# A change to a kernel

A Trainium2 kernel in Tile. Each change is traced through the code before it is run; then its result is given, and at the end why.

## The inputs

From the reference program:

~~~python
D_MODEL = 1024
BATCH = 1
SEQ = 1024
DEPTH = 1
N_META = 16
D_CONV = D_MODEL
CONV_WIDTH = 31
HG_HEADS = 8
HG_DK = 128
HG_DV = D_MODEL // HG_HEADS
D_HK = HG_HEADS * HG_DK
D_HV = HG_HEADS * HG_DV
CHUNK = 64
EPS = 1e-6
SPLIT_SIZES = (D_CONV, D_CONV, D_CONV, D_HK, D_HK, D_HV, D_HV, D_MODEL, D_MODEL)
D_IN = D_CONV * 3 + D_HK * 2 + D_HV * 2 + D_MODEL * 2
_first_inputs = first_inputs
_narrow_inputs = first_inputs
LEFT_CHUNKS = 8
BAND = (LEFT_CHUNKS + 1) * CHUNK
ATT_HEAD_DIM = 64
ATT_HEADS = D_MODEL // 128
ATT_WIDTH = ATT_HEADS * ATT_HEAD_DIM
REL_CLIP = 128
CONV_CH = D_MODEL // 4
CONV_K = 3
SG_WIDTH = D_MODEL // 4
SG_GROUPS = 4
SG_GROUP_DIM = SG_WIDTH // SG_GROUPS
SG_BLOCK = 128
GROUP_DIM = 64
MIX_WIDTH = ATT_WIDTH + CONV_CH + SG_WIDTH
N_GROUPS = MIX_WIDTH // GROUP_DIM
IN_WIDTH = 3 * ATT_WIDTH + 3 * CONV_CH + 2 * SG_WIDTH
D_FF = 4 * D_MODEL
_first_inputs_2 = second_inputs
_narrow_inputs_2 = second_inputs
D_MIX = D_MODEL
OFF_Q = 0
def setup_inputs(seed=0):
    out = dict(first_inputs(seed))
    for name, value in second_inputs(seed + 1).items():
        if name != "x":
            out[name + "_2"] = value
    for name, value in third_inputs(seed + 2).items():
        if name != "x":
            out[name + "_3"] = value
    return out
def setup_inputs(seed=0):
    import zlib
    import numpy as np
    out = dict(_drawn_inputs(seed))
    spreads = {}
    factors = {'rel_bias_2': 2.765}
    for name, (base, spread) in spreads.items():
        noise = np.random.default_rng([zlib.crc32(name.encode()), seed]).standard_normal(out[name].shape)
        drawn = base * np.exp(spread * noise) if base else spread * noise
        out[name] = __import__('jax').numpy.asarray(drawn.astype(out[name].dtype))
    for name, factor in factors.items():
        out[name] = (out[name] * factor).astype(out[name].dtype)
    return out
~~~

## The kernel

This version passes the check below. Parts that the changes do not touch are left out, as marked.

~~~python
from contextlib import ExitStack
import numpy as np
import concourse.bass as bass
from concourse import mybir
F32 = mybir.dt.float32
F32R = mybir.dt.float32r
I32 = mybir.dt.int32
AF = mybir.ActivationFunctionType
ALU = mybir.AluOpType
AX = mybir.AxisListType
PSUM = bass.MemoryType.PSUM
DRAM = bass.MemoryType.DRAM
T = 1024
NM = 16
TM = T + NM
KT = 8
OPS = ("P1", "P2", "P5", "P6", "P7", "P4", "P3")
HALF = 512
XA = NM + HALF
SLOT = 4 * (14 + TM)
WN = 8 * 264
WSPLIT = 4
ALPHA = 2.0 ** 0.25
T2 = ((0, HALF), (HALF, HALF))
NEG = -1e30
VEC_SIZES = (
# ... lines 27 to 31 left out
VECS = {}
NV = 0
# ... lines 34 to 36 left out
class Body:
    def __init__(self, ctx, tc, ins, out):
# ... lines 39 to 41 left out
        self.const = e(tc.tile_pool(name="const", bufs=1))
        self.wp = e(tc.tile_pool(name="wp", bufs=2))
        self.hs = e(tc.tile_pool(name="hs", bufs=8))
        self.dr = e(tc.tile_pool(name="dr", bufs=1, space=DRAM))
        self.psd = e(tc.tile_pool(name="psd", bufs=4, space=PSUM))
        self.pss = e(tc.tile_pool(name="pss", bufs=4, space=PSUM))
        self.wk = e(tc.tile_pool(name="wk", bufs=2))
        nc = self.nc
        c = self.const
        self.vecs = c.tile([128, NV], F32, name="vecs")
        self.ones = c.tile([128, 128], F32, name="ones")
        nc.vector.memset(self.ones, 1.0)
        self.eps6 = c.tile([128, 1], F32, name="eps6")
        nc.vector.memset(self.eps6, 1e-6)
        self.eps5 = c.tile([128, 1], F32, name="eps5")
        nc.vector.memset(self.eps5, 1e-5)
        self.one1 = c.tile([128, 1], F32, name="one1")
        nc.vector.memset(self.one1, 1.0)
    def phase(self, name, bufs=2):
        self.end_phase()
        self.ph = ExitStack()
        self.pw = self.ph.enter_context(self.tc.tile_pool(name="pw" + name, bufs=bufs))
        return self.pw
    def end_phase(self):
        if getattr(self, "ph", None) is not None:
            self.ph.close()
        self.ph = None
    def hp(self):
        return self.tc.high_priority(3000)
    def vec(self, name, j=None, n=1):
        o, k = VECS[name]
        if j is None:
            return self.vecs[:, o:o + k]
        return self.vecs[:, o + j:o + j + n]
    def slot(self, shape, dt=F32, name="slot"):
        return self.hs.tile(shape, dt, tag="slot", name=name)
    def halves(self, name, dt=F32):
        return [self.slot([128, KT, HALF], dt, name=f"{name}{j}") for j in range(2)]
    def wload(self, parts=1):
        ap = self.wq.pop(0)
        n = ap.shape[-1]
        raw = self.wp.tile([128, WN], F32, tag="wraw", name="wraw", bufs=1)[:, :n]
        for o in range(0, n, n // parts):
            self.nc.sync.dma_start(out=raw[:, o:o + n // parts], in_=ap[:, o:o + n // parts])
        return raw, *(self.wp.tile([128, WN], F32R, tag=tag, name=tag)[:, :n] for tag in ("whi", "wlo"))
    def wsplit(self, w, parts=range(WSPLIT)):
        n = w[0].shape[-1] // WSPLIT
        for o in parts:
            self.split(*(a[:, n * o:n * o + n] for a in w))
    def wnext(self, priority=400):
        if not self.wq:
            return
        with self.tc.high_priority(priority):
            w = self.wload()
            self.wsplit(w)
        self.wready.append(w[1:])
    def wget(self, ahead=True):
        if not self.wready:
            self.wnext()
        r = self.wready.pop(0)
        if ahead:
            self.wnext()
        return r
    def split(self, src, hi, lo):
        self.nc.scalar.copy(out=hi, in_=src)
        self.nc.vector.tensor_tensor(out=lo, in0=src, in1=hi.bitcast(F32), op=ALU.subtract)
    def mm3(self, ps, w, x, first, last):
        mm = self.nc.tensor.matmul
        mm(ps, w[0], x[0], start=first, stop=False)
        mm(ps, w[0], x[1], start=False, stop=False)
        mm(ps, w[1], x[0], start=False, stop=last)
    def psum_d(self):
        return self.psd.tile([128, 512], F32, tag="d", name="psd")
    def psum_s(self):
        return self.pss.tile([128, 512], F32, tag="s", name="pss")
    def dense(self, w, f, x, t0=0, n=HALF, kt=KT, ks=None):
        ps = self.psum_d()[:, :n]
        v = [a.rearrange("p (f k c) -> p f k c", k=kt, c=128) for a in w]
        ks = list(ks or range(kt))
        for k in ks:
            y = x(k) if callable(x) else [a[:, k] for a in x]
            self.mm3(ps, [a[:, f, k] for a in v], [a[:, t0:t0 + n] for a in y], k == ks[0], k == ks[-1])
        return ps
    def dense_tok(self, w, x, t0, n=128):
        nf = w[0].shape[-1] // 8
        ps = self.psum_d()[:n, :nf]
        if nf == 256:
            v = [a.rearrange("p (f k c) -> p k f c", k=KT, c=128) for a in w]
        else:
            v = [a.rearrange("p (k c) -> p k c", k=KT) for a in w]
        for k in range(KT):
            self.mm3(ps, [a[:, k, t0:t0 + n] for a in x], [a[:, k] for a in v], k == 0, k == KT - 1)
        return ps
    def colsum(self, src, lhsT=None):
        ps = self.psum_s()[:, :src.shape[-1]]
        self.nc.tensor.matmul(ps, self.ones if lhsT is None else lhsT, src, start=True, stop=True)
        return ps
    def rstd(self, dst, src, scale, eps):
        self.nc.scalar.activation(out=dst, in_=src, func=AF.Sqrt, scale=scale, bias=eps[:dst.shape[0]])
        self.nc.vector.reciprocal(out=dst, in_=dst)
        return dst
    def t(self, tag="t", n=512, dt=F32):
        return self.wk.tile([128, XA], dt, tag=tag, name=tag, bufs=1 if tag == "acc" else 2)[:, :n]
    def p(self, tag, n=TM, **kw):
        return self.pw.tile([128, n], F32, tag=tag, name=tag, **kw)
    def squares(self, c, scale=None, add=None):
        V, S = self.nc.vector, self.nc.scalar
        acc = None
        for k in range(KT):
            x = c(k) if callable(c) else c[:, k]
            sq = self.t("acc" if k == 0 else "t", x.shape[-1])
            kw = {} if scale is None else {"scale": scale[:, k:k + 1]}
            S.activation(out=sq, in_=x, func=AF.Square, **kw)
            if k:
                (add or V).tensor_tensor(out=acc, in0=acc, in1=sq, op=ALU.add)
            else:
                acc = sq
        return acc
    def columns(self, acc):
        n = acc.shape[-1]
        ps = self.psum_s()
        for i, t in enumerate(range(0, n, 128)):
            m = min(128, n - t)
            self.nc.tensor.matmul(ps[:m, i:i + 1], acc[:, t:t + m], self.ones[:, 0:1], start=True, stop=True)
        return ps[:, 0:i + 1]
    def row(self, col, n=None):
        n = n or 128 * col.shape[-1]
        ps = self.psum_s()[:, :n]
        for i, t in enumerate(range(0, n, 128)):
            m = min(128, n - t)
            self.nc.tensor.matmul(ps[:, t:t + m], col[:m, i:i + 1].to_broadcast([m, 128]), self.ident[:m, :m], start=True, stop=True)
        return ps
    def head_wide(self, col):
        wide = self.t("r")
        self.nc.scalar.copy(out=wide.rearrange("p (m c) -> p m c", c=64), in_=col.unsqueeze(2).to_broadcast([128, 8, 64]))
        return wide
    def head_rows(self, wide):
        ps = self.psum_s()
        for m in range(4):
            c = slice(128 * m, 128 * m + 128)
            self.nc.tensor.matmul(ps[:, c], wide[:, c], self.ident, start=True, stop=True)
        return ps
    def col(self):
        return self.wk.tile([128, 4], F32, tag="col", name="col", bufs=8)
    def split_scaled(self, src, scale, hi, lo):
        self.nc.scalar.activation(out=hi, in_=src, func=AF.Copy, scale=scale)
        self.nc.vector.scalar_tensor_tensor(out=lo, in0=src, scalar=scale, in1=hi.bitcast(F32), op0=ALU.mult, op1=ALU.subtract)
    def layernorm_T(self, c, eps, tag="t"):
        V, S = self.nc.vector, self.nc.scalar
        acc = self.t("acc")
        V.tensor_tensor(out=acc, in0=c(0), in1=c(1), op=ALU.add)
        for k in range(2, KT):
            V.tensor_tensor(out=acc, in0=acc, in1=c(k), op=ALU.add)
        mu = self.col()
        S.activation(out=mu, in_=self.columns(acc), func=AF.Copy, scale=1.0 / 1024)
        mu = self.row(mu)
        acc = self.t("acc")
        for k in range(KT):
            V.tensor_tensor(out=c(k), in0=c(k), in1=mu, op=ALU.subtract)
            sq = acc if k == 0 else self.t(tag)
            S.activation(out=sq, in_=c(k), func=AF.Square)
            if k:
                V.tensor_tensor(out=acc, in0=acc, in1=sq, op=ALU.add)
        r = self.row(self.rstd(self.col(), self.columns(acc), 1.0 / 1024, eps))
        for k in range(KT):
            V.tensor_tensor(out=c(k), in0=c(k), in1=r, op=ALU.mult)
    def split_halves(self, src, name, shape=None):
        Y = []
        for hf in range(2):
            y = [self.slot([128, KT, HALF], F32R, name=f"{name}{hf}{j}") for j in range(2)]
            for k in range(KT):
                self.split(src(hf, k), y[0][:, k], y[1][:, k])
            Y.append(y)
        return Y
    def order(self):
        i = self.i
        W = i["w_in"]
# ... lines 219 to 228 left out
        W = i["w_in_2"]
# ... lines 230 to 236 left out
    def run(self):
        nc = self.nc
        self.x0 = [self.slot([128, KT, n], name="xf") for n in (XA, HALF)]
        self.ident = self.const.tile([128, 128], F32, name="ident")
        def load(hf, u):
            n = self.x0[hf].shape[-1] // 2
            for k in range(0, KT, 4):
                t = XA * hf + n * u
                nc.sync.dma_start(out=self.x0[hf][:, k:k + 4, n * u:n * u + n], in_=self.i["xT"][:, k:k + 4, t:t + n])
        with self.hp():
            o = VECS["lb0"][0]
            nc.sync.dma_start(out=self.vecs[:, o:o + 16], in_=self.i["vecs"][:, o:o + 16])
            load(0, 0)
            nc.sync.dma_start(out=self.ident, in_=self.i["ident"])
            self.lb = self.bounds()
            self.wq, self.wready = self.order(), []
            self.w0 = self.wload(2)
            self.wready.append(self.w0[1:])
        load(0, 1)
        for j in (slice(0, o), slice(o + 16, NV)):
            nc.sync.dma_start(out=self.vecs[:, j], in_=self.i["vecs"][:, j])
        load(1, 0)
        load(1, 1)
        H = self.block1()
        self.block3(*self.block2(H))
        self.end_phase()
    def out_proj(self, Y, w_name, ks, res, alpha, post, start=None, each=None):
        V = self.nc.vector
        H, kept = [], {}
        for hf in range(2):
# ... lines 267 to 269 left out
            for p in (2, 3, 1, 0) if hf else range(4):
                w = kept[p] if p in kept else self.wget(hf == 1 or p < 3)
                if hf == 0 and p > 1:
                    kept[p] = w
                for j in range(2):
                    kt = 2 * p + j
                    xr = self.t("xr")
                    with self.hp():
                        self.nc.gpsimd.dma_start(out=xr, in_=res(hf, kt))
                    ps = self.dense(w, j, Y[hf], ks=ks)
                    with self.hp():
                        if alpha is None:
                            V.tensor_tensor(out=h[:, kt], in0=ps, in1=xr, op=ALU.add)
                        else:
                            V.scalar_tensor_tensor(out=h[:, kt], in0=xr, scalar=alpha, in1=ps, op0=ALU.mult, op1=ALU.add)
                    if each is not None:
                        each(hf, kt, h[:, kt])
                if hf == 1 and p == 2:
                    self.wnext()
            if post is not None:
                post(hf, h)
            H.append(h)
        return H
    def mlp_up(self, B, H, up, late=None):
        nc = self.nc
        V, S, PE = nc.vector, nc.scalar, nc.tensor
        self.phase("m", 4)
        hd = self.dr.tile([128, 4, 7, 4, HALF], F32, name="hd")
        def activate(dst, src=None):
            S.activation(out=dst, in_=dst if src is None else src, func=AF.Relu)
            S.activation(out=dst, in_=dst, func=AF.Square)
            return dst
        def store(p, name, src):
            nc.gpsimd.dma_start(out=hd[:, p // 4, OPS.index(name), p % 4], in_=src)
        def sums(p, b11, b12, b21, b22):
            t2, t3, t4 = (self.p("v", HALF) for _ in range(3))
            V.tensor_tensor(out=t3, in0=b22, in1=b12, op=ALU.subtract)
            V.tensor_tensor(out=b12, in0=b12, in1=b11, op=ALU.subtract)
            V.tensor_tensor(out=t2, in0=b22, in1=b12, op=ALU.subtract)
            V.tensor_tensor(out=t4, in0=b21, in1=t2, op=ALU.subtract)
            for name, x in (("P7", t3), ("P5", b12), ("P6", t2), ("P4", t4)):
                store(p, name, x)
        ws = [self.wget(), self.wget(False)]
        hid = {}
        for hf in range(2):
            if hf:
                (b11, b21), (b12, b22) = ([h[:, 4 * kh:4 * kh + 4] for kh in range(2)] for h in H)
                TT = [self.slot([128, 2, 4, HALF], F32R, name=f"T{j}") for j in range(1, 3)]
# ... lines 318 to 333 left out
            for p in range(2):
                for j in range(2):
                    ps = self.dense(ws[p], j, lambda k: [B[hf][k // 4][:, x, k % 4] for x in range(2)])
                    with self.hp():
                        h = hid[j, hf, p] = activate(self.t((("t", "r"), ("xr", "acc"))[hf][j]), ps)
                        if (j, hf) != (0, 1):
                            store(p, {(0, 0): "P1", (1, 0): "P2", (1, 1): "P3"}[j, hf], h)
# ... lines 341 to 345 left out
        NS = 14
        seq = [(n, name) for n in range(NS) for name in OPS]
        st = [{} for _ in range(NS)]
        ring = []
        def load(n):
            if n < NS:
                raw = self.wp.tile([128, WN], F32, tag="wraw", name="wraw", bufs=1)[:, :2048]
                nc.sync.dma_start(out=raw, in_=self.i[up][2 + n])
                st[n]["A"] = {(f + 1, k + 1): raw[:, 1024 * f + 512 * k:1024 * f + 512 * k + 512] for f in range(2) for k in range(2)}
        def prepare(i):
            n, name = seq[i]
            z = st[n]
            if i % 2 == 0:
                tag = ("whi", "wlo")[i // 2 % 2]
                ring.append(self.wp.tile([128, WN], F32R, tag=tag, name=tag)[:, :2048].rearrange("p (o x c) -> p o x c", o=2, x=2))
            op = z[name] = ring[-1][:, i % 2]
            A = z["A"]
            def combine(key, x, y, o, dst=None):
                z[key] = self.p("s", HALF) if dst is None else dst
                V.tensor_tensor(out=z[key], in0=x, in1=y, op=o)
# ... lines 366 to 378 left out
        def product(i):
            n, name = seq[i]
            z = st[n]
            ps = z["ps"] = self.psum_s() if i % 2 else self.psum_d()
            w, x = z[name], moving[name]
            for k in range(4):
                c = slice(128 * k, 128 * k + 128)
                self.mm3(ps, [w[:, y, c] for y in range(2)], [x[:, y, k] for y in range(2)], k == 0, k == 3)
            def add(dst, src, ps=ps):
                V.tensor_tensor(out=dst, in0=ps, in1=src, op=ALU.add)
                return dst
            with self.hp():
                if name == "P1":
                    z["P1s"] = self.t("r")
# ... lines 393 to 398 left out
                elif name == "P6":
                    z["U2"] = add(self.t("xr"), z["P1s"])
                elif name == "P7":
                    z["U3"] = add(self.t("acc"), z["U2"])
                    add(z["U2"], z["U2"], z["P5s"])
                    z["B22"] = activate(add(self.t("r"), z["U3"], z["P5s"]))
# ... lines 405 to 412 left out
        AHEAD = 6
# ... lines 414 to 421 left out
    def mlp_down(self, hd, res, alpha, down, done, tokens=False, step=None):
        nc = self.nc
        V, S = nc.vector, nc.scalar
# ... lines 425 to 428 left out
        def fetch(i):
            name, c = seq[i]
            A[i] = self.slot([128, 2, 4 * HALF], name="A")
            for j, x in enumerate(blocks[name]):
                nc.sync.dma_start(out=A[i][:, j], in_=down[c, x])
        def prepare(i):
            name, c = seq[i]
            raw = [self.p("s" if i % 2 or not i else "v", HALF) for _ in range(4)]
            for k in range(4):
                nc.gpsimd.dma_start(out=raw[k], in_=hd[:, c, OPS.index(name), k])
            x = self.slot([128, 2, 4, HALF], F32R, name="Bx")
            w = [self.wp.tile([128, WN], F32R, tag=tag, name=tag)[:, :4 * HALF] for tag in ("whi", "wlo")]
# ... lines 441 to 447 left out
            for k in range(4):
                u = slice(HALF * k, HALF * k + HALF)
                if a is not None:
                    V.tensor_tensor(out=dst[:, u], in0=a[:, u], in1=b[:, u], op=o)
# ... lines 452 to 454 left out
        def add(dst, x, y):
            V.tensor_tensor(out=dst, in0=x, in1=y, op=ALU.add)
        def residual(dst, src, hf, fh, m):
            i, j = (hf, fh) if tokens else (fh, hf)
            xr = self.t("xr")
            nc.gpsimd.dma_start(out=xr, in_=res[:, 4 * i + m, HALF * j:HALF * j + HALF])
            V.scalar_tensor_tensor(out=dst, in0=xr, scalar=alpha, in1=src, op0=ALU.mult, op1=ALU.add)
        def evacuate(name, m, ps):
            u2, c11, c22, u3 = H
# ... lines 464 to 479 left out
        def product(i):
# ... lines 481 to 486 left out
                    t = self.slot([128, 2, 4, HALF], name=f"sum{j}")
                    H.extend((t[:, 0], t[:, 1]))
            if name == "P4":
                u2, _, c22, u3 = (h[:, c] for h in H)
                add(u2, u2, c22)
                add(c22, c22, u3)
                residual(u3, u3, 0, 1, c)
                residual(c22, c22, 1, 1, c)
                residual(u2, u2, 1, 0, c)
                done(1, 1, c, c22)
            elif name in ("P5", "P3"):
                done(0, int(name == "P3"), c, H[1 if name == "P5" else 3][:, c])
            if step is not None:
                step(name, c)
            for m in range(4):
                ps = banks[name][m]
                for k in range(4):
                    if tokens:
                        a = [x[:, y, k, 128 * m:128 * m + 128] for y in range(2)]
                        b = [y[:, HALF * k:HALF * k + HALF] for y in w]
                    else:
                        a = [y[:, HALF * k + 128 * m:HALF * k + 128 * m + 128] for y in w]
                        b = [x[:, y, k] for y in range(2)]
                    self.mm3(ps, a, b, c == 0 and k == 0, c == 3 and k == 3)
                if c == 3:
                    with self.hp():
                        evacuate(name, m, ps)
        fetch(0)
        fetch(1)
        for i in range(-1, len(seq)):
            if i + 1 < len(seq):
                with self.tc.high_priority(100):
                    prepare(i + 1)
                    if i + 3 < len(seq):
                        fetch(i + 3)
            if i >= 0:
                product(i)
        self.wnext()
        u2, c11, c22, u3 = H
        return [[c11, u3], [u2, c22]]
    def block1(self):
        nc, tc = self.nc, self.tc
        V, S = nc.vector, nc.scalar
        wk = self.phase("1", 4)
        X = []
        for hf, xf in enumerate(self.x0):
            n = xf.shape[-1]
            X.append([self.slot([128, KT, n], F32R, name=f"X{hf}{j}") for j in range(2)])
            for u in (slice(u0, u0 + n // 2) for u0 in range(0, n, n // 2)):
                full, rest = divmod(n // 2, 128)
                acc, r = self.squares(xf[:, :, u]), self.col()
                first = hf == u.start == 0
                if first:
                    self.wsplit(self.w0, (0, 1))
                ps = self.columns(acc)
                self.rstd(r[:, :full], ps[:, :full], 1.0 / 1024, self.eps6)
                if rest:
                    self.rstd(r[:rest, full:full + 1], ps[:rest, full:full + 1], 1.0 / 1024, self.eps6)
                row = self.row(r, n // 2)
                for k in range(KT):
                    V.scalar_tensor_tensor(out=xf[:, k, u], in0=xf[:, k, u], scalar=self.vec("norm_g", k), in1=row,
                                           op0=ALU.mult, op1=ALU.mult)
                    self.split(xf[:, k, u], *(x[:, k, u] for x in X[hf]))
                if first:
                    self.wsplit(self.w0, (2, 3))
        ALL = ((0, 0, 0, 264), (264, 0, 264, 264), (XA, 1, 0, HALF))
        NOM = ((0, 0, NM, HALF), (HALF, 1, 0, HALF))
        lb = self.lb
        od = self.dr.tile([128, KT, T], F32, name="od")
        gates = [self.dr.tile([128, KT, T], F32, name=nm) for nm in ("mconv", "mrec")]
        CA = [self.slot([128, 4, 14 + TM], name=f"CA{j}") for j in range(2)]
        for j in range(2):
            nc.gpsimd.memset(CA[j][:, :, 0:14], 0.0)
        C = lambda hf, k: CA[k // 4][:, k % 4, HALF * hf:HALF * hf + HALF]
        sa = self.slot([128, 2304 + 1152 + 320 + 128], name="hgA")
        sb = self.slot([128, 4 * 1024 + 2], name="hgB")
        v = sa[:, 0:2304].rearrange("p (m c) -> p m c", m=9)
        kT = sa[:, 2304:3456].rearrange("p (m c) -> p m c", m=9)
        masks = sa[:, 3456:3776].bitcast(I32).rearrange("p (l c) -> p l c", l=5)
        nc.sync.dma_start(out=masks, in_=self.i["masks"])
        st = [sb[:, 128 * m:128 * m + 128] for m in range(8)] + [sa[:, 3776:]]
        ob = sb[:, 0:1024]
        attn = sb[:, 1024:2048]
        qs = [sb[:, 2048 + 1025 * j:2048 + 1025 * j + 1025] for j in range(2)]
        nc.gpsimd.memset(attn, 0.0)
        for hp in range(4):
            wf = self.wget(hp > 0)
            fs, ks = [self.p("A"), self.p("A")], []
            for d, hf, t0, n in ALL:
                for j in range(2):
                    S.activation(out=fs[j][:, d:d + n], in_=self.dense(wf, j, X[hf], t0, n), func=AF.Sigmoid)
            for j in range(2):
                h = 2 * hp + j
                f = fs[j]
                V.tensor_scalar(out=f, in0=f, scalar1=lb[:, 3, h:h + 1], scalar2=lb[:, 0, h:h + 1],
                                op0=ALU.mult, op1=ALU.add)
                k = self.p("A")
                V.tensor_scalar(out=k, in0=f, scalar1=-1.0, scalar2=1.0, op0=ALU.mult, op1=ALU.add)
                ks.append(k)
            if hp == 0:
                self.wnext(0)
            wq = self.wget()
            for j in range(2):
                for d, hf, t0, n in NOM:
                    S.activation(out=qs[j][:, 1 + d:1 + d + n], in_=self.dense(wq, j, X[hf], t0, n), func=AF.Silu)
            wi = self.wget()
            for m in range(9):
                hf, t0, n = (0, 0, NM) if m == 8 else (0, NM + 128 * m, 128) if m < 4 else (1, 128 * (m - 4), 128)
                S.copy(out=v[:n, m], in_=self.dense_tok(wi, X[hf], t0, n))
            for j in range(2):
                self.hgrn_head(2 * hp + j, fs[j], ks[j], qs[j], v[:, :, 128 * j:128 * j + 128], attn, masks, kT, st, ob, od)
            wb, wa = self.wget(), self.wget()
            for j in range(2):
                kt = 2 * hp + j
                a = CA[kt // 4][:, kt % 4]
                for d, hf, t0, n in ALL:
                    g = self.t("t", n)
                    ps = self.dense(wb, j, X[hf], t0, n)
                    with self.hp():
                        S.activation(out=g, in_=ps, func=AF.Sigmoid)
                    ps = self.dense(wa, j, X[hf], t0, n)
                    with self.hp():
                        V.tensor_tensor(out=a[:, 14 + d:14 + d + n], in0=ps, in1=g, op=ALU.mult)
                with tc.high_priority(-100000):
                    for t0, n in T2:
                        c = self.t("acc")
                        S.activation(out=c, in_=a[:, t0:t0 + n], func=AF.Identity, scale=self.vec("conv_w", 31 * kt),
                                     bias=self.vec("conv_b", kt))
                        for i in range(1, 31):
                            V.scalar_tensor_tensor(out=c if i < 30 else a[:, t0:t0 + n], in0=a[:, t0 + i:t0 + i + n],
                                                   scalar=self.vec("conv_w", 31 * kt + i), in1=c,
                                                   op0=ALU.mult, op1=ALU.add)
            for dr in gates:
                w = self.wget()
                for j in range(2):
                    for d, hf, t0, n in NOM:
                        g = self.t("t")
                        ps = self.dense(w, j, X[hf], t0, n)
                        with self.hp():
                            S.activation(out=g, in_=ps, func=AF.Sigmoid)
                        nc.gpsimd.dma_start(out=dr[:, 2 * hp + j, d:d + n], in_=g)
        O = self.halves("O")
        for p in range(4):
            w = self.wget()
            for j in range(2):
                kt = 2 * p + j
                for hf, (_, x, t0, n) in enumerate(NOM):
                    o = O[hf][:, kt]
                    nc.gpsimd.dma_start(out=o, in_=od[:, kt, HALF * hf:HALF * hf + HALF])
                    g = self.t("t")
                    ps = self.dense(w, j, X[x], t0, n)
                    with self.hp():
                        S.activation(out=g, in_=ps, func=AF.Silu)
                    V.tensor_tensor(out=o, in0=o, in1=g, op=ALU.mult)
        for hf in range(2):
            self.layernorm_T(lambda k: C(hf, k), self.eps6, "xr")
            for k in range(KT):
                S.activation(out=C(hf, k), in_=C(hf, k), func=AF.Silu, scale=self.vec("ln_g", k), bias=self.vec("ln_b", k))
        zd = self.dr.tile([128, KT, T], F32, name="zd")
        for p in range(4):
            w = self.wget()
            for j in range(2):
                for d, hf, t0, n in NOM:
                    g = self.t("t")
                    ps = self.dense(w, j, X[hf], t0, n)
                    with self.hp():
                        S.activation(out=g, in_=ps, func=AF.Silu)
                    nc.gpsimd.dma_start(out=zd[:, 2 * p + j, d:d + n], in_=g)
        def convolved():
            for hf in range(2):
                for k in range(KT):
                    g = self.t("r")
                    nc.gpsimd.dma_start(out=g, in_=zd[:, k, HALF * hf:HALF * hf + HALF])
                    c = C(hf, k)
                    V.tensor_tensor(out=c, in0=c, in1=g, op=ALU.mult)
        M = None
        for src, gate in ((lambda hf, k: O[hf][:, k], gates[1]), (C, gates[0])):
            Y = self.split_halves(src, "Y")
            first = M is None
            if first:
                M = self.halves("M")
                convolved()
            for p in range(4):
                w = self.wget()
                for j in range(2):
                    kt = 2 * p + j
                    for hf, (t0, n) in enumerate(T2):
                        g = self.t("xr")
                        with self.hp():
                            nc.gpsimd.dma_start(out=g, in_=gate[:, kt, t0:t0 + n])
                        ps = self.dense(w, j, Y[hf])
                        m = M[hf][:, kt]
                        with self.hp():
                            V.tensor_tensor(out=m if first else g, in0=ps, in1=g, op=ALU.mult)
                        if not first:
                            V.tensor_tensor(out=m, in0=m, in1=g, op=ALU.add)
        Y = self.split_halves(lambda hf, k: M[hf][:, k], "Ym")
        self.end_phase()
        gg = self.const.tile([128, 8], F32, name="gg")
        V.tensor_tensor(out=gg, in0=self.vec("final_g"), in1=self.vec("mix_g"), op=ALU.mult)
        self.x2 = self.dr.tile([128, KT, T], F32, name="x2")
        self.N = []
        H = self.out_proj(Y, "w_out", range(KT), lambda hf, kt: self.i["xT"][:, kt, NM + HALF * hf:NM + HALF * hf + HALF], None, None,
                          lambda hf: self.N.append([self.slot([128, KT, HALF], F32R, name=f"N{hf}{j}") for j in range(2)]),
                          lambda hf, kt, h: self.split_scaled(h, gg[:, kt:kt + 1], self.N[hf][0][:, kt], self.N[hf][1][:, kt]))
        self.rc, self.rb = [], []
        for hf, h in enumerate(H):
            r1, r2 = self.col(), self.col()
            self.rstd(r1, self.columns(self.squares(h)), 1.0 / 1024, self.eps6)
            V.tensor_tensor(out=r2, in0=r1, in1=self.columns(self.squares(h, self.vec("final_g"))), op=ALU.mult)
            V.tensor_tensor(out=r2, in0=r1, in1=r2, op=ALU.mult)
            self.rstd(r2, r2, 1.0 / 1024, self.eps6)
            V.tensor_tensor(out=r2, in0=r1, in1=r2, op=ALU.mult)
            self.rc.append(r2)
            rb = self.t("xr")
            S.copy(out=rb, in_=self.row(r2))
            self.rb.append(rb)
            rb = self.row(r1)
            for k in range(KT):
                V.scalar_tensor_tensor(out=h[:, k], in0=h[:, k], scalar=self.vec("final_g", k), in1=rb, op0=ALU.mult, op1=ALU.mult)
                nc.gpsimd.dma_start(out=self.x2[:, k, HALF * hf:HALF * hf + HALF], in_=h[:, k])
    def bounds(self):
        V, S = self.nc.vector, self.nc.scalar
        lb = self.const.tile([128, 4, 8], F32, name="lb")
        V.tensor_tensor(out=lb[:, 0], in0=self.vec("lb0"), in1=self.vec("lb1"), op=ALU.max)
        for j in range(2):
            V.tensor_tensor(out=lb[:, 1 + j], in0=self.vec(f"lb{j}"), in1=lb[:, 0], op=ALU.subtract)
            S.activation(out=lb[:, 1 + j], in_=lb[:, 1 + j], func=AF.Exp)
        V.tensor_tensor(out=lb[:, 2], in0=lb[:, 1], in1=lb[:, 2], op=ALU.add)
        V.reciprocal(out=lb[:, 2], in_=lb[:, 2])
        V.tensor_tensor(out=lb[:, 0], in0=lb[:, 1], in1=lb[:, 2], op=ALU.mult)
        V.tensor_scalar(out=lb[:, 3], in0=lb[:, 0], scalar1=-1.0, scalar2=1.0, op0=ALU.mult, op1=ALU.add)
        return lb
    def hgrn_head(self, h, f, k, q, v, attn, masks, kT, st, ob, od):
        nc = self.nc
        V, S, PE = nc.vector, nc.scalar, nc.tensor
        unit = lambda m: slice(NM + 128 * m, NM + 128 * m + 128)
        G, g0 = f, NM
        for lv in range(7):
            L = 1 << lv
# ... lines 727 to 729 left out
            if L < 32:
                for m in range(8):
                    PE.matmul(ps[:, 64 * m:64 * m + 64], k[:, unit(m)], sel(q)[:, m * 64 // L:(m + 1) * 64 // L],
                              start=True, stop=True)
                V.copy_predicated(out=sel(attn).rearrange("p (m n) l -> p m n l", m=8),
                                  mask=masks[:, lv].rearrange("p (n l) -> p n l", l=L).unsqueeze(1).to_broadcast([128, 8, 64 // L, L]),
                                  data=ps.rearrange("p (m n l) -> p m n l", m=8, l=L))
            else:
                for j in range(64 // L):
                    b = slice(64 * j, 64 * j + L)
                    blocks = lambda a: a.rearrange("p (m n l) -> p m n l", m=8, l=L)[b, :, j]
                    for m in range(8):
                        PE.matmul(blocks(ps)[:, m], k[:, unit(m)][:, b], sel(q)[:, m * (64 // L) + j], start=True, stop=True)
                    S.copy(out=sel(attn).rearrange("p (m n) l -> p m n l", m=8)[b, :, j], in_=blocks(ps))
            g = G[:, g0:g0 + T // L].rearrange("p (n two) -> p n two", two=2)
            V.tensor_tensor(out=sel(q), in0=sel(q), in1=g[:, :, 0:1].to_broadcast([128, n, L]), op=ALU.mult)
# ... lines 746 to 749 left out
            V.tensor_tensor(out=kv, in0=kv, in1=gk[:, :, 1:2].to_broadcast([128, n2, L]), op=ALU.mult)
            G2 = self.t("xr", n2)
            V.tensor_tensor(out=G2, in0=gk[:, :, 0], in1=gk[:, :, 1], op=ALU.mult)
            G, g0 = G2, (NM // (2 * L) if o0 == 0 else 0)
        ps = self.psum_s()
        PE.transpose(ps[:NM, :128], k[:, 0:NM], self.ident)
        S.copy(out=kT[:NM, 8], in_=ps[:NM, :128])
        for b in range(2):
            ps = self.psum_s()
            for i in range(4):
                PE.transpose(ps[:, 128 * i:128 * i + 128], k[:, unit(4 * b + i)], self.ident)
            S.copy(out=kT[:, 4 * b:4 * b + 4], in_=ps)
        ps = self.psum_s()
        PE.matmul(ps[:, :128], kT[:NM, 8], v[:NM, 8], start=True, stop=True)
        S.copy(out=st[0], in_=ps[:, :128])
        for b in range(2):
            ps = self.psum_s()
            for i in range(4):
                m = 4 * b + i
                PE.matmul(ps[:, 128 * i:128 * i + 128], kT[:, m], v[:, m], start=True, stop=True)
            for i in range(4):
                m = 4 * b + i
                V.scalar_tensor_tensor(out=st[m + 1], in0=st[m], scalar=G[:, m:m + 1],
                                       in1=ps[:, 128 * i:128 * i + 128], op0=ALU.mult, op1=ALU.add)
        for b in range(2):
            ps = self.psum_s()
            for i in range(4):
                m = 4 * b + i
                c = slice(128 * m + (i == 0), 128 * m + 128)
                o = ps[:, c.start - 512 * b - 1:c.stop - 512 * b - 1]
                PE.matmul(o, v[:, m], attn[:, c], start=True, stop=False)
                PE.matmul(o, st[m], q[:, c], start=False, stop=True)
            PE.matmul(ps[:, 511:512], st[4 * b + 4], q[:, 512 * b + 512:512 * b + 513], start=True, stop=True)
            o = ob[:, 512 * b:512 * b + 512]
            S.copy(out=o, in_=ps)
            sq = self.t("r")
            S.activation(out=sq, in_=ps, func=AF.Square)
            r = self.rstd(self.t("r"), self.colsum(sq), 1.0 / 128, self.eps6)
            V.scalar_tensor_tensor(out=o, in0=o, scalar=self.vec("gnorm_g", h), in1=r, op0=ALU.mult, op1=ALU.mult)
            nc.gpsimd.dma_start(out=od[:, h, 512 * b:512 * b + 512], in_=o)
    def block2(self, _):
        nc, tc = self.nc, self.tc
        V, S, PE = nc.vector, nc.scalar, nc.tensor
        N = self.N
        wk = self.phase("2", 2)
        rb, rc = self.rb, self.rc
        sgw = self.t("acc").rearrange("p (g t) -> p g t", g=4)
        nc.sync.dma_start(out=sgw, in_=self.i["sg_w"])
        tril = wk.tile([128, 128], F32, name="tril", bufs=1)
        nc.sync.dma_start(out=tril, in_=self.i["tri"])
        V.tensor_tensor(out=sgw, in0=sgw, in1=tril.unsqueeze(1).to_broadcast([128, 4, 128]), op=ALU.mult)
        vt = self.slot([128, 8, 512], name="vt")
        ws = [self.wget(), self.wget()]
        for hf in range(2):
            for p in range(2):
                for m in range(4 * hf, 4 * hf + 4):
                    ps = self.dense_tok(ws[p], N[hf], 128 * (m % 4))
                    with self.hp():
                        S.copy(out=vt[:, m, 256 * p:256 * p + 256], in_=ps)
        for m in range(8):
            S.activation(out=vt[:, m], in_=vt[:, m], func=AF.Copy, scale=rc[m // 4][:, m % 4:m % 4 + 1])
        blk = wk.tile([128, 2], F32, name="blk", bufs=1)
        V.memset(blk, 0.0)
# ... lines 813 to 816 left out
        def project(i):
            w = self.wget()
            for hf in range(2):
                for j in range(2):
                    ps = self.dense(w, j, N[hf])
                    hi, lo = (qk[i % 2][:, j, x, HALF * hf:HALF * hf + HALF] for x in range(2))
                    a = self.t("t")
                    V.scalar_tensor_tensor(out=a, in0=ps, scalar=0.125 if j == 0 else 1.0, in1=rb[hf], op0=ALU.mult, op1=ALU.mult)
                    self.split(a, hi, lo)
                    yield
        def scores(i, e, m, bias, ss):
            nk = min(m + 1, 5)
            c0, b0, n = 128 * (m + 1 - nk), 128 * (5 - nk), 128 * nk
            rows = slice(64 * e, 64 * e + 64)
            ql = [qk[i % 2][rows, 0, x, 128 * m:128 * m + 128] for x in range(2)]
            s = self.p("sc", 640)
            st = self.p("st", 3, bufs=4)
            step = n if n <= 512 else n // 2
            for o in range(0, n, step):
# ... lines 836 to 838 left out
                with self.tc.high_priority(500):
                    V.tensor_tensor_reduce(out=s[:, o:o + step], in0=ps[:, :step], in1=bias[:, b0 + o:b0 + o + step], scale=1.0,
                                           scalar=st[:, 1:2] if o else NEG, op0=ALU.add, op1=ALU.max,
                                           accum_out=st[:, 0:1] if o + step == n else st[:, 1:2])
# ... lines 843 to 922 left out
        bs = wk.tile([128, 8, 6], F32, name="bs", bufs=1)
        mv = wk.tile([128, 8, 2], F32, name="mv", bufs=1)
# ... lines 925 to 938 left out
        gr = wk.tile([128, 8, 4], F32, name="gr", bufs=1)
# ... lines 940 to 974 left out
        Z = []
        for hf in range(2):
# ... lines 977 to 1007 left out
        res = self.dr.tile([128, KT, T], F32, name="res")
        B = []
        def post(hf, h):
            r = self.row(self.rstd(self.col(), self.columns(self.squares(h)), 1.0 / 1024, self.eps6))
            B.append([self.slot([128, 2, 4, HALF], F32R, name=f"B{hf}{j}") for j in range(2)])
            for k in range(KT):
                V.scalar_tensor_tensor(out=h[:, k], in0=h[:, k], scalar=self.vec("mlp_g", k), in1=r, op0=ALU.mult, op1=ALU.mult)
                b = B[hf][k // 4]
                self.split(h[:, k], b[:, 0, k % 4], b[:, 1, k % 4])
        Hn = self.out_proj(Z, "w_out_2", (0, 1, 2, 3, 6, 7, 4, 5), lambda hf, kt: self.x2[:, kt, HALF * hf:HALF * hf + HALF], None, post,
                          each=lambda hf, kt, h: nc.gpsimd.dma_start(out=res[:, kt, HALF * hf:HALF * hf + HALF], in_=h))
        self.x3 = self.dr.tile([128, KT, T], F32, name="x3")
        g = self.vec("fin2_g")
        squares, tiles = {}, []
        def operand(hf, kt, h):
            if len(self.N) == hf:
                self.N.append([self.slot([128, KT, HALF], F32R, name=f"N{hf}{j}") for j in range(2)])
            self.split_scaled(h, g[:, kt:kt + 1], self.N[hf][0][:, kt], self.N[hf][1][:, kt])
        def done(hf, fh, m, h):
            first = hf not in squares
            if first:
                squares[hf] = self.t("r" if hf else "acc")
            sq = squares[hf] if first else self.t("t")
            S.activation(out=sq, in_=h, func=AF.Square)
            if not first:
                V.tensor_tensor(out=squares[hf], in0=squares[hf], in1=sq, op=ALU.add)
            if (hf, fh) == (1, 0):
                operand(hf, m, h)
            else:
                tiles.append((hf, 4 * fh + m, h))
        def step(name, c):
            if name == "P3" and c > 1:
                for x in [x for x in tiles if c == 3 or x[0] == 0]:
                    operand(*x)
                    tiles.remove(x)
        H = self.mlp_down(self.mlp_up(B, Hn, "w_up_2"), res, 1.0, self.i["w_down_2"], done, step=step)
        self.rc, self.rb = [], []
        def scale(hf):
            r = self.rstd(self.col(), self.columns(squares[hf]), 1.0 / 1024, self.eps6)
            rb = self.t("r")
            S.copy(out=rb, in_=self.row(r))
            self.rc.append(r)
            self.rb.append(rb)
        def store(hf):
            for k in range(KT):
                h = H[hf][k // 4][:, k % 4]
                V.scalar_tensor_tensor(out=h, in0=h, scalar=g[:, k:k + 1], in1=self.rb[hf], op0=ALU.mult, op1=ALU.mult)
            for k in range(0, KT, 4):
                nc.gpsimd.dma_start(out=self.x3[:, k:k + 4, HALF * hf:HALF * hf + HALF], in_=H[hf][k // 4])
        return scale, store
    def block3(self, scale, store):
        nc, tc = self.nc, self.tc
        V, S, PE = nc.vector, nc.scalar, nc.tensor
        X, rb, rc = self.N, self.rb, self.rc
        wk = self.phase("3", 2)
        one = lambda name, shape: wk.tile(shape, F32, name=name, bufs=1)
# ... lines 1064 to 1069 left out
        for hf in range(2):
# ... lines 1071 to 1084 left out
        for hf in range(2):
# ... lines 1086 to 1092 left out
        V.tensor_scalar(out=c3(lf), in0=gt[:, :, 4:8], scalar1=-1.0, scalar2=None, op0=ALU.mult)
        V.tensor_tensor(out=c3(l2), in0=gt[:, :, 4:8], in1=c3(lf), op=ALU.min)
        S.activation(out=l2, in_=l2, func=AF.Exp)
        S.activation(out=l2, in_=l2, func=AF.Ln, bias=self.one1)
        V.tensor_scalar_min(out=c3(lf), in0=gt[:, :, 4:8], scalar1=0.0)
        V.tensor_tensor(out=lf, in0=lf, in1=l2, op=ALU.subtract)
# ... lines 1099 to 1101 left out
        S.copy(out=a, in_=ps[:, :32])
        V.tensor_tensor(out=c3(b), in0=gt[:, :, 0:4], in1=c3(a), op=ALU.subtract)
# ... lines 1104 to 1107 left out
        S.copy(out=rows, in_=ps[:32, 0:256].rearrange("p (j t) -> p j t", j=2))
        cm = one("cm", [32, 128])
        V.tensor_tensor_scan(out=cm, data0=rows[:, 0], data1=rows[:, 0], initial=-3.0e38, op0=ALU.max, op1=ALU.max)
# ... lines 1111 to 1114 left out
        S.copy(out=r1[:, 0:2], in_=ps[:1, 0:64].rearrange("p (j t) -> p j t", j=2))
        V.tensor_tensor(out=r1[:, 1], in0=r1[:, 0], in1=r1[:, 1], op=ALU.add)
# ... lines 1117 to 1120 left out
        V.tensor_copy(out=r1[:, 3, 4:32], in_=r1[:, 2, 0:28])
        V.tensor_tensor(out=r1[:, 4], in0=r1[:, 0], in1=r1[:, 3], op=ALU.add)
        V.tensor_tensor(out=r1[:, 4], in0=r1[:, 4], in1=r1[:, 2], op=ALU.subtract)
        S.activation(out=r1[:, 4], in_=r1[:, 4], func=AF.Exp)
        V.tensor_tensor(out=r1[:, 5], in0=r1[:, 0], in1=r1[:, 2], op=ALU.subtract)
# ... lines 1126 to 1128 left out
        S.copy(out=bc, in_=ps[:, :96].rearrange("p (j t) -> p j t", j=3))
# ... lines 1130 to 1132 left out
        V.tensor_tensor(out=mx, in0=ps[:, 0:32], in1=bc[:, 0], op=ALU.max)
        V.tensor_tensor(out=si, in0=bc[:, 0], in1=mx, op=ALU.subtract)
        S.activation(out=si, in_=si, func=AF.Exp)
        V.tensor_tensor(out=em, in0=a, in1=mx, op=ALU.add)
        S.activation(out=em, in_=em, func=AF.Exp, scale=-1.0)
        V.tensor_tensor(out=we, in0=b, in1=bc[:, 2], op=ALU.add)
        S.activation(out=we, in_=we, func=AF.Exp)
        ps = self.psum_s()
        PE.transpose(ps[:32, 0:128], mx, self.ident)
        R = one("R", [32, 128])
        S.activation(out=R, in_=ps[:32, 0:128], func=AF.Copy, scale=-1.0)
# ... lines 1144 to 1263 left out
        Z = []
        for hf in range(2):
# ... lines 1266 to 1270 left out
        B = []
        res = self.dr.tile([128, 8, 1024], F32, name="res")
        def post(hf, h):
            self.layernorm_T(lambda k: h[:, k], self.eps5)
            B.append([self.slot([128, 2, 4, HALF], F32R, name=f"B{hf}{j}") for j in range(2)])
            for k in range(KT):
                S.activation(out=h[:, k], in_=h[:, k], func=AF.Identity, scale=self.vec("ln1_g", k), bias=self.vec("ln1_b", k))
                b = B[hf][k // 4]
                self.split(h[:, k], b[:, 0, k % 4], b[:, 1, k % 4])
        H = self.out_proj(Z, "w_out_3", (4, 5, 6, 7, 0, 1, 2, 3), lambda hf, kt: self.x3[:, kt, HALF * hf:HALF * hf + HALF], ALPHA, post)
        def turn(hf):
            for m in range(4):
                for fh in range(2):
                    ps = self.psum_s()
                    for k in range(4):
                        PE.transpose(ps[:, 128 * k:128 * k + 128], H[hf][:, 4 * fh + k, 128 * m:128 * m + 128], self.ident)
                    t = self.t("acc" if m % 3 == 2 else "xr")
                    (V.tensor_copy if hf and fh else S.copy)(out=t, in_=ps)
                    nc.gpsimd.dma_start(out=res[:, 4 * hf + m, HALF * fh:HALF * fh + HALF], in_=t)
        turn(0)
        hd = self.mlp_up(B, H, "w_ff1_3", lambda: turn(1))
        gb = self.wp.tile([128, WN], F32, tag="wraw", name="ln2", bufs=1)[:, :2048].rearrange("p (j c) -> p j c", j=2)
        nc.sync.dma_start(out=gb, in_=self.i["ln2"])
        bs, mv = self.p("bs", 8 * 12, bufs=1).rearrange("p (c h s) -> p c h s", c=8, h=2), self.p("mv", 8 * 3, bufs=1).rearrange("p (c s) -> p c s", c=8)
        tiles = {}
# ... lines 1296 to 1315 left out
def pairs(w, nf=2):
    k, n = w.shape
    kt = 16 // nf
    return np.ascontiguousarray(
        w.reshape(k // (128 * kt), kt, 128, n // (128 * nf), nf, 128).transpose(0, 3, 2, 4, 1, 5).reshape(-1, 128, 2048))
def cols(v):
    return v.reshape(-1, 128).T
def layout(d):
# ... lines 1324 to 1369 left out
    for lv in range(5):
        L = 1 << lv
# ... lines 1372 to 1377 left out
def kernel(**inputs):
# ... lines 1379 to 1383 left out
    aps = {n[3:-5]: nc.dram_tensor(n, v.shape, mybir.dt.from_np(v.dtype), kind="ExternalInput").ap() for n, v in arrays.items()}
    out = nc.dram_tensor("out_0_dram", (128, 8, 1024), F32, kind="ExternalOutput").ap()
# ... lines 1386 to 1392 left out
~~~

## The check

Each version is built for the chip and then run in the instruction-level simulator with its race detector on. The run must end, and the outputs must be finite and agree with the reference within bounds. A version can fail by a data race, a semaphore race, a deadlock, NaN or inf, wrong values, a read of memory that it has not written, or a refusal by the build. The simulator fills memory that was never written with NaN and refuses most reads of bytes that still belong to an earlier tile. Tile gives a tile its slot at its first write; tiles of one tag take their slots in the order in which the code first writes them, while other ready work may be reordered; a deadlock over slots is found when the kernel is built.

## Change 1, to the kernel above

~~~diff
--- before.py
+++ after.py
@@ -144,16 +144,16 @@
         return self.wk.tile([128, XA], dt, tag=tag, name=tag, bufs=1 if tag == "acc" else 2)[:, :n]
     def p(self, tag, n=TM, **kw):
         return self.pw.tile([128, n], F32, tag=tag, name=tag, **kw)
-    def squares(self, c, scale=None, add=None):
+    def squares(self, c, scale=None, tag="acc"):
         V, S = self.nc.vector, self.nc.scalar
         acc = None
         for k in range(KT):
             x = c(k) if callable(c) else c[:, k]
-            sq = self.t("acc" if k == 0 else "t", x.shape[-1])
+            sq = self.t(tag if k == 0 else "t", x.shape[-1])
             kw = {} if scale is None else {"scale": scale[:, k:k + 1]}
             S.activation(out=sq, in_=x, func=AF.Square, **kw)
             if k:
-                (add or V).tensor_tensor(out=acc, in0=acc, in1=sq, op=ALU.add)
+                V.tensor_tensor(out=acc, in0=acc, in1=sq, op=ALU.add)
             else:
                 acc = sq
         return acc
@@ -529,13 +529,14 @@
         V, S = nc.vector, nc.scalar
         wk = self.phase("1", 4)
         X = []
-        for hf, xf in enumerate(self.x0):
+        def normed(hf):
+            xf = self.x0[hf]
             n = xf.shape[-1]
             X.append([self.slot([128, KT, n], F32R, name=f"X{hf}{j}") for j in range(2)])
-            for u in (slice(u0, u0 + n // 2) for u0 in range(0, n, n // 2)):
+            for i, u in enumerate(slice(u0, u0 + n // 2) for u0 in range(0, n, n // 2)):
                 full, rest = divmod(n // 2, 128)
-                acc, r = self.squares(xf[:, :, u]), self.col()
-                first = hf == u.start == 0
+                acc, r = self.squares(xf[:, :, u], tag=("r", "xr")[i]), self.col()
+                first = hf == i == 0
                 if first:
                     self.wsplit(self.w0, (0, 1))
                 ps = self.columns(acc)
@@ -558,23 +559,46 @@
         for j in range(2):
             nc.gpsimd.memset(CA[j][:, :, 0:14], 0.0)
         C = lambda hf, k: CA[k // 4][:, k % 4, HALF * hf:HALF * hf + HALF]
-        sa = self.slot([128, 2304 + 1152 + 320 + 128], name="hgA")
-        sb = self.slot([128, 4 * 1024 + 2], name="hgB")
-        v = sa[:, 0:2304].rearrange("p (m c) -> p m c", m=9)
-        kT = sa[:, 2304:3456].rearrange("p (m c) -> p m c", m=9)
-        masks = sa[:, 3456:3776].bitcast(I32).rearrange("p (l c) -> p l c", l=5)
-        nc.sync.dma_start(out=masks, in_=self.i["masks"])
-        st = [sb[:, 128 * m:128 * m + 128] for m in range(8)] + [sa[:, 3776:]]
-        ob = sb[:, 0:1024]
-        attn = sb[:, 1024:2048]
-        qs = [sb[:, 2048 + 1025 * j:2048 + 1025 * j + 1025] for j in range(2)]
-        nc.gpsimd.memset(attn, 0.0)
         for hp in range(4):
-            wf = self.wget(hp > 0)
             fs, ks = [self.p("A"), self.p("A")], []
-            for d, hf, t0, n in ALL:
+            def forget(x):
+                for d, hf, t0, n in ALL:
+                    for j in range(2):
+                        if hf == x:
+                            S.activation(out=fs[j][:, d:d + n], in_=self.dense(wf, j, X[hf], t0, n), func=AF.Sigmoid)
+            def query(x):
+                d, hf, t0, n = NOM[x]
                 for j in range(2):
-                    S.activation(out=fs[j][:, d:d + n], in_=self.dense(wf, j, X[hf], t0, n), func=AF.Sigmoid)
+                    S.activation(out=qs[j][:, 1 + d:1 + d + n], in_=self.dense(wq, j, X[hf], t0, n), func=AF.Silu)
+            if hp == 0:
+                wf = self.wget(False)
+                normed(0)
+                sb = self.slot([128, 4 * 1024 + 2], name="hgB")
+                qs = [sb[:, 2048 + 1025 * j:2048 + 1025 * j + 1025] for j in range(2)]
+                self.wnext(0)
+                forget(0)
+                wq = self.wget(False)
+                query(0)
+                normed(1)
+                sa = self.slot([128, 2304 + 1152 + 320 + 128], name="hgA")
+                v = sa[:, 0:2304].rearrange("p (m c) -> p m c", m=9)
+                kT = sa[:, 2304:3456].rearrange("p (m c) -> p m c", m=9)
+                masks = sa[:, 3456:3776].bitcast(I32).rearrange("p (l c) -> p l c", l=5)
+                nc.sync.dma_start(out=masks, in_=self.i["masks"])
+                st = [sb[:, 128 * m:128 * m + 128] for m in range(8)] + [sa[:, 3776:]]
+                ob = sb[:, 0:1024]
+                attn = sb[:, 1024:2048]
+                nc.gpsimd.memset(attn, 0.0)
+                forget(1)
+                self.wnext()
+                query(1)
+            else:
+                wf = self.wget()
+                forget(0)
+                forget(1)
+                wq = self.wget()
+                query(0)
+                query(1)
             for j in range(2):
                 h = 2 * hp + j
                 f = fs[j]
@@ -583,12 +607,6 @@
                 k = self.p("A")
                 V.tensor_scalar(out=k, in0=f, scalar1=-1.0, scalar2=1.0, op0=ALU.mult, op1=ALU.add)
                 ks.append(k)
-            if hp == 0:
-                self.wnext(0)
-            wq = self.wget()
-            for j in range(2):
-                for d, hf, t0, n in NOM:
-                    S.activation(out=qs[j][:, 1 + d:1 + d + n], in_=self.dense(wq, j, X[hf], t0, n), func=AF.Silu)
             wi = self.wget()
             for m in range(9):
                 hf, t0, n = (0, 0, NM) if m == 8 else (0, NM + 128 * m, 128) if m < 4 else (1, 128 * (m - 4), 128)
~~~

### Trace

1. The diff, hunk by hunk.
 - `squares`: parameter `add` becomes `tag="acc"`. The first square goes to `self.t(tag)`, and the sums are always on VectorE.
 - Normalisation loop: becomes `normed(hf)`. The accumulator tag is `("r", "xr")[i]`, and `first` is `hf == i == 0`.
 - The `sa`/`sb` block moves into the `hp == 0` branch, `sb` before `normed(1)` and `sa` after it. `CA` stays ahead and so now precedes `X`.
 - `forget(x)` and `query(x)` wrap the two projections. At `hp == 0` they run half by half, with `wget(False)`, `wnext(0)`, `wget(False)`, `wnext()`.
 - The old `wq` block after the `ks` loop is removed.

2. Is every call of `squares` still legal? The printed callers pass `xf[:, :, u], tag=...`, `h`, and `h, self.vec("final_g")`; none passes `add`. Omitted parts cannot be checked here. Among the printed calls the signature fits.

3. Accumulator tags. `t` gives tags other than "acc" two buffers of XA = 528 columns; the widths here are 264 and 256. `normed(0)` takes one "r" and one "xr", and `normed(1)` takes one more of each. Each is read by its own adds and by the matmuls of `columns(acc)`, and by nothing later. The next "r" and "xr" are in `hgrn_head`, later in code, so their slots can be released first. The remaining squares use "t", distinct from the accumulator, so `acc` is not overwritten by its own addends.

4. The shapes in `normed`. For hf 0, n = 528 and the halves are 0:264 and 264:528: full = 2, rest = 8. `columns` writes columns 0, 1 on 128 partitions and column 2 on 8. The two `rstd` calls read `ps[:, :2]` and `ps[:8, 2:3]`, and `row(r, 264)` reads `col[:8, 2:3]`. For hf 1 the halves are 256 wide, full = 2, rest = 0. `first` is true only for hf 0, i 0, the same trip as `hf == u.start == 0`. Nothing unwritten is read.

5. Slots of tag "slot", 8 of them, by first write in the new order:
 - xf0 and xf1 take 1 and 2, from the DMAs in `run`.
 - CA0 and CA1 take 3 and 4, from the memsets.
 - X00 and X01 take 5 and 6, in `normed(0)`.
 - `sb` takes 7, first written by the Silu of `query(0)`.
 - X10 takes 8, in `normed(1)`.
 - X11 is the ninth and needs a release: the last readers of xf0 are the `self.split(xf[:, k, u], ...)` calls of `normed(0)`, which need only X00 and X01.
 - `sa` is the tenth and needs xf1, whose last readers are the splits of `normed(1)`, all ahead of the masks DMA in code.

 Live afterwards: four X, two CA, `sa`, `sb`, exactly 8.

6. Could the order make a cycle? X10 must come after `sb`'s first write. That write needs X00, X01, w0 and w1, and none of these needs X10. `sa`'s first write, `nc.sync.dma_start(out=masks, ...)`, waits for `normed(1)`, which needs xf1 loaded, X10 and X11. The xf1 loads are traced in `run` before `block1`, and the w1 load precedes the masks in code. A weight load queued behind the masks on that queue is w2, which `normed(1)` does not use. No edge points back.

7. Weight tiles. `wready` starts as `[w0[1:]]`. `wf = self.wget(False)` pops w0 before it is written, but only as views; `normed(0)` then runs `wsplit(self.w0, (0, 1))` and `(2, 3)`, all four parts, before `forget(0)` reads them. `wnext(0)` puts w1 in the second whi/wlo pair; its raw tile, bufs=1, waits for w0's splits. `wget(False)` pops w1 as `wq`.

8. Is w0 still held when w2 asks for its slot? `forget(1)` reads w0, and it stands before `self.wnext()`. w2's writes therefore wait on matmuls traced earlier, which need X10, X11 and PSUM only. `query(1)` still reads w1, which is untouched. Next `wi = self.wget()` pops w2 and loads w3 over w1, after `query(1)`. The sequence w0 = wf, w1 = wq, w2 = wi is the old one, so no weight is matched to the wrong projection.

9. For hp 1 to 3: `wget()` pops wf and loads wq ahead; `forget(0)` and `forget(1)` read wf; then `wget()` pops wq and loads wi into wf's pair, after both reads. The `ks` arithmetic, now behind `query`, reads `fs` and no weight.

10. Coverage. `forget(0)` writes columns 0:264 and 264:528 of `fs`, and `forget(1)` writes 528:1040 = TM. The test `if hf == x` precedes `X[hf]`, so `X[1]` is not indexed before it exists. `query(0)` writes qs columns 1:513 and `query(1)` 513:1025. Column 0 of `qs` is written neither before nor after; the printed output matmuls begin at `128 * m + (i == 0)`, and the definition of `sel` in `hgrn_head` is left out and unchanged.

11. Does the late `nc.gpsimd.memset(attn, 0.0)` touch queries already written? `attn` is `sb[:, 1024:2048]` and `qs` starts at 2048, ending at 4098. No overlap. The memset precedes `hgrn_head`'s first `copy_predicated`, with the dependency tracked on the tile.

12. Names. `wf`, `wq` and `qs` are block1 locals read through closures after assignment. `v`, `kT`, `masks`, `st`, `ob`, `attn` are assigned on trip 0 and persist. `forget` and `query` are redefined each trip with that trip's `fs`. The later `first = M is None` no longer shares a name with the normalisation.

13. PSUM and engines. `dense` still takes psd tiles of 4, each evacuated in `forget` and `query` by one ScalarE activation; `columns` and `row` use pss. In the changed lines GPSIMD gets only an SBUF memset, which matters since the Trainium skill gives it no PSUM access. VectorE's `scalar_tensor_tensor` with `in1=row` has one PSUM tensor, within the one-PSUM-input limit. Pool sizes do not grow.

14. Weighing: no printed line yields a fault. The riskiest access is X11 taking xf0's slot while xf1 is still live, with `sa` next; it is closed by xf0's readers all lying in `normed(0)` and by `sa` being written after `normed(1)`. Second is w2 over w0, closed by `forget(1)` preceding `self.wnext()`. The remaining doubt lies in omitted lines, such as an unseen `add=` caller. The forecast is a pass.

Verdict before the run: it passes the check (chance of passing: 90 in 100).

### Result

The version passed the check.

## Why change 1 passed

A near version deadlocked:

~~~text
DeadlockException: Deadlock detected!
Tile wraw_664 (needed by I-665, InstDMACopy from kernel.py::85) is waiting for a slot of tag 'wraw' (without tag= or offset=, a tile's tag is its name) of pool 'wp' (bufs=1); all of that tag's slots are held by wraw_594.
Tile whi_596 (needed by I-598, InstTensorCopy from kernel.py::106) is waiting for a slot of tag 'whi' (without tag= or offset=, a tile's tag is its name) of pool 'wp' (bufs=2); all of that tag's slots are held by whi_104, whi_262.
[cut]
~~~

From that version to this one:

~~~diff
--- before.py
+++ after.py
@@ -560,15 +560,4 @@
             nc.gpsimd.memset(CA[j][:, :, 0:14], 0.0)
         C = lambda hf, k: CA[k // 4][:, k % 4, HALF * hf:HALF * hf + HALF]
-        sa = self.slot([128, 2304 + 1152 + 320 + 128], name="hgA")
-        sb = self.slot([128, 4 * 1024 + 2], name="hgB")
-        v = sa[:, 0:2304].rearrange("p (m c) -> p m c", m=9)
-        kT = sa[:, 2304:3456].rearrange("p (m c) -> p m c", m=9)
-        masks = sa[:, 3456:3776].bitcast(I32).rearrange("p (l c) -> p l c", l=5)
-        nc.sync.dma_start(out=masks, in_=self.i["masks"])
-        st = [sb[:, 128 * m:128 * m + 128] for m in range(8)] + [sa[:, 3776:]]
-        ob = sb[:, 0:1024]
-        attn = sb[:, 1024:2048]
-        qs = [sb[:, 2048 + 1025 * j:2048 + 1025 * j + 1025] for j in range(2)]
-        nc.gpsimd.memset(attn, 0.0)
         for hp in range(4):
             fs, ks = [self.p("A"), self.p("A")], []
@@ -585,4 +574,6 @@
                 wf = self.wget(False)
                 normed(0)
+                sb = self.slot([128, 4 * 1024 + 2], name="hgB")
+                qs = [sb[:, 2048 + 1025 * j:2048 + 1025 * j + 1025] for j in range(2)]
                 self.wnext(0)
                 forget(0)
@@ -590,4 +581,13 @@
                 query(0)
                 normed(1)
+                sa = self.slot([128, 2304 + 1152 + 320 + 128], name="hgA")
+                v = sa[:, 0:2304].rearrange("p (m c) -> p m c", m=9)
+                kT = sa[:, 2304:3456].rearrange("p (m c) -> p m c", m=9)
+                masks = sa[:, 3456:3776].bitcast(I32).rearrange("p (l c) -> p l c", l=5)
+                nc.sync.dma_start(out=masks, in_=self.i["masks"])
+                st = [sb[:, 128 * m:128 * m + 128] for m in range(8)] + [sa[:, 3776:]]
+                ob = sb[:, 0:1024]
+                attn = sb[:, 1024:2048]
+                nc.gpsimd.memset(attn, 0.0)
                 forget(1)
                 self.wnext()
~~~

The risk is the eight buffers of tag `slot` (`bufs=8`). Here their first writes run x0[0], x0[1], CA0, CA1, X00, X01, `sb`, X10. X11, the ninth, takes x0[0]'s slot, whose last readers are the splits of `normed(0)`. `sa`, the tenth, takes x0[1]'s, because its first write, the masks DMA, now stands after `normed(1)`.

In the near version the masks DMA and `nc.gpsimd.memset(attn, 0.0)` came before `normed(0)`. Then x0[0], x0[1], CA0, CA1, `sa`, `sb`, X00, X01 filled all eight. X10 could take x0[0]'s slot, but X11 needed x0[1]'s, and x0[1] is read by the very `self.split(xf[:, k, u], ...)` calls that write X11.

The printed message shows the likely consequence; it is cut and names no `slot` tile. whi_104 and whi_262 are likely w0 and w1, held for `forget(1)` and `query(1)`, which need X[1]. So whi_596 gets no slot, wraw_594 is not released, and wraw_664 waits.

The deciding rule, a slot at first write and in code order within a tag, comes from the stated terms of the check; the sizes come from the code. The near version yielded no program.

On a chip. No chip run of this version is shown, and a pass in the simulator leaves that open.

The trace in hindsight. The forecast was right. Step 5 decided it, with step 6. Recounted: eight first writes end at X10, X11 gets x0[0]'s slot, `sa` x0[1]'s, and four X, two CA, `sa` and `sb` make 8 live. Step 14 named the right access, X11 and `sa`, and the right closing lines. Step 2 (an unseen `add=` caller) and step 10 (the definition of `sel`) rested on left-out lines; the pass settles both for the simulator. Steps 6 to 8 rightly found no cycle between w0, w1, w2 and X.

To carry over. When tiles sharing one tag are reordered so that work interleaves, list their first writes in code order against `bufs`, and check that each tile past the last slot takes one whose remaining users neither write that tile nor wait for work that needs it.
